# A change to a kernel

A Trainium2 kernel in Tile. Each change is traced through the code before it is run; then its result is given, and at the end why.

## The inputs

From the reference program:

~~~python
D_MODEL = 1024
BATCH = 1
SEQ = 256
DEPTH = 2
D_ATTN = D_MODEL // 2
N_ATTN_HEADS = 8
HEAD_DIM = D_ATTN // N_ATTN_HEADS
N_KV = 2
HEADS_PER_KV = N_ATTN_HEADS // N_KV
D_REC = D_MODEL - D_ATTN
N_REC_BLOCKS = 8
REC_BW = D_REC // N_REC_BLOCKS
L_CMP = 32
STRIDE = 16
L_SLC = 64
N_SEL = 16
N_LOCAL = 2
W_WIN = 512
CMP_HID = 2 * HEAD_DIM
NSA_QB = 64
R_CMP = L_CMP // STRIDE
R_SLC = L_SLC // STRIDE
N_GATES = 3
CONV_W = 4
C_LRU = 8.0
D_FF = 2816
N_EXPERTS = 8
TOP_K = 2
D_FF_EXPERT = 3584
MOE_BLOCK = 256
N_DENSE = (DEPTH + 1) // 2
N_MOE = DEPTH // 2
PLE_DIM = 256
RMS_EPS = 1e-6
NEG_INF = -1e30
KV_W = N_KV * HEAD_DIM
IN_SPLITS = (D_ATTN, KV_W, KV_W, KV_W, KV_W, KV_W, KV_W, N_ATTN_HEADS * N_GATES, D_REC, D_REC)
IN_COLS = sum(IN_SPLITS)
kernel_name = 'hybrid_nsa_rglru_moe_ple'
~~~

The reference program's inputs, by name, type and shape:

~~~text
x: float32 [1, 256, 1024]
p: float32 [2, 1, 256, 256]
attn_norm: float32 [2, 1024]
w_in: float32 [2, 1024, 2328]
cmp_pos: float32 [2, 2, 32, 64]
cmp_w1: float32 [2, 2, 2048, 128]
cmp_w2: float32 [2, 2, 128, 64]
conv_w: float32 [2, 4, 512]
conv_b: float32 [2, 512]
lru_wa: float32 [2, 8, 64, 64]
lru_ba: float32 [2, 512]
lru_wx: float32 [2, 8, 64, 64]
lru_bx: float32 [2, 512]
lru_lambda: float32 [2, 512]
out_norm_attn: float32 [2, 512]
out_norm_rec: float32 [2, 512]
w_out: float32 [2, 1024, 1024]
ffn_norm: float32 [2, 1024]
dense_w_gate: float32 [1, 1024, 2816]
dense_w_up: float32 [1, 1024, 2816]
dense_w_down: float32 [1, 2816, 1024]
router_w: float32 [1, 1024, 8]
moe_w_gate: float32 [1, 8, 1024, 3584]
moe_w_up: float32 [1, 8, 1024, 3584]
moe_w_down: float32 [1, 8, 3584, 1024]
ple_norm: float32 [2, 1024]
ple_w_gate: float32 [2, 1024, 1024]
ple_w_proj: float32 [2, 256, 1024]
final_norm: float32 [1024]
~~~

## The kernel

This version passes the check below. Parts that the changes do not touch are left out, as marked.

~~~python
import itertools
from contextlib import ExitStack
import concourse.bass as bass
import concourse.tile as tile
from concourse import mybir
from concourse.bass import ds
from concourse._compat import with_exitstack
F32 = mybir.dt.float32
F32R = mybir.dt.float32r
I32 = mybir.dt.int32
U32 = mybir.dt.uint32
AF = mybir.ActivationFunctionType
# ... lines 13 to 15 left out
P = 128
T = 256
NB = 2
D = 1024
KC = 8
# ... lines 21 to 25 left out
D_FFE = 3584
NE = 8
# ... lines 28 to 32 left out
NRAW = 6
NSPL = 5
NRAW2 = 2
NRG = 12
def f32(ap):
    return ap.bitcast(F32)
@with_exitstack
def decoder_trunk(ctx, tc, x, p, attn_norm, w_in, cmp_pos, cmp_w1, cmp_w2, conv_w, conv_b, lru_wa, lru_ba,
                  lru_wx, lru_bx, lru_lambda, out_norm_attn, out_norm_rec, w_out, ffn_norm, dense_w_gate,
                  dense_w_up, dense_w_down, router_w, moe_w_gate, moe_w_up, moe_w_down, ple_norm, ple_w_gate,
                  ple_w_proj, final_norm, out, stop=None):
    nc = tc.nc
    MM = nc.tensor.matmul
    const = ctx.enter_context(tc.tile_pool(name="const", bufs=1))
    ring = ctx.enter_context(tc.tile_pool(name="ring", bufs=NSPL))
    small = ctx.enter_context(tc.tile_pool(name="small", bufs=4))
    psum = ctx.enter_context(tc.tile_pool(name="psum", bufs=8, space=PSUM))
    cnt = [0]
    def uid(s):
        cnt[0] += 1
        return f"{s}_{cnt[0]}"
    def pst(s="ps"):
        return psum.tile([P, 512], F32, name=uid(s), tag="ps")
# ... lines 56 to 58 left out
    def piece(key, srcs, kc, n, split="k"):
        pieces.append((key, srcs, kc, n, split))
    def cols(w, c0, c1, k0=0, k1=KC):
        return w[k0 * P:k1 * P, c0:c1].rearrange("(k p) n -> p k n", p=P)
    for i in range(DEPTH):
        w = w_in[i]
        def two(nm, hf):
            c0 = {"xr": 1304, "yg": 1816}[nm] + hf * 256
            piece((i, nm, hf), [(slice(0, 256), None, cols(w, c0, c0 + 256))], KC, 256, "c")
        def qpiece(a):
            piece((i, "q", a), [(slice(0, 128), None, cols(w, a * 128, a * 128 + 128)),
                                (slice(128, 256), None, cols(w, 256 + a * 128, 384 + a * 128))], KC, 256, "q")
        for a in range(2):
            piece((i, "v", a), [(slice(0, 128), None, cols(w, 896, 1024, 4 * a, 4 * a + 4)),
                                (slice(128, 280), None, cols(w, 1152, 1304, 4 * a, 4 * a + 4))], 4, 280)
        two("xr", 0)
# ... lines 75 to 87 stand in the diff
        for hf in range(2):
            c0 = hf * 512
            sr = []
            for g in range(2):
                sr.append((slice(0, 512), g, wo[g * 256:g * 256 + 256, c0:c0 + 512].rearrange(
                    "(c d) n -> d c n", d=64)))
            piece((i, "woa", hf), sr, 4, 512)
        pp = lambda: piece((i, "pp"), [(slice(0, 1024), None, cols(ple_w_proj[i], 0, 1024, 0, 2))], 2, 1024)
        if i == 0:
            pp()
            for j in range(D_FF // 256):
                piece((i, "G", j), [(slice(0, 256), None, cols(dense_w_gate[0], j * 256, j * 256 + 256))], KC, 256, "c")
                piece((i, "U", j), [(slice(0, 256), None, cols(dense_w_up[0], j * 256, j * 256 + 256))], KC, 256, "c")
                if j:
                    piece((i, "D", j - 1), [(slice(0, 1024), None,
                                            cols(dense_w_down[0], 0, 1024, 2 * j - 2, 2 * j))], 2, 1024)
            j = D_FF // 256
# ... lines 105 to 128 stand in the diff
                                          cols(ple_w_gate[i], hf * 512, hf * 512 + 512, 4 * a, 4 * a + 4))], 4, 512)
    keys = {pc[0]: n for n, pc in enumerate(pieces)}
    loaded, ready = {}, {}
    nload, nsplit = [0], [0]
    slots = [None]
    def emit_load(upto):
        while nload[0] <= min(upto, len(pieces) - 1):
            key, srcs, kc, n, split = pieces[nload[0]]
            nload[0] += 1
            if slots[0] is not None and len(key) == 4 and key[1][0] == "e":
                pool, tag, bufs = next(slots[0])
            else:
                pool, tag, bufs = ring, "raw", NRAW
            raw = pool.tile([P, SLOT], F32, name=uid("raw"), tag=tag, bufs=bufs)
            rv = raw[:, :kc * n].rearrange("p (k n) -> p k n", n=n)
            for sl, g, ap in srcs:
                dst = rv if g is None else rv[g * 64:(g + 1) * 64]
                nc.sync.dma_start(dst[:, :, sl], ap)
            loaded[key] = raw, rv
    def emit_split(upto):
        while nsplit[0] <= min(upto, len(pieces) - 1):
            key, srcs, kc, n, split = pieces[nsplit[0]]
            emit_load(nsplit[0])
            nsplit[0] += 1
            raw, rv = loaded.pop(key)
            if split is None:
                ready[key] = rv
                continue
            out2 = []
            for m in range(2):
                hi = ring.tile([P, HALF], F32R, name=uid("hi"), tag="hi", bufs=NSPL)
# ... lines 160 to 171 left out
                nc.scalar.activation(ho, src, AF.Copy)
                nc.vector.tensor_tensor(lo_, src, f32(ho), op=ALU.subtract)
# ... lines 174 to 180 stand in the diff
        if len(a) == 1:
            MM(o, lhsT=a[0], rhs=b[0], start=first, stop=last, skip_group_check=True)
            return
        MM(o, lhsT=a[0], rhs=b[0], start=first, stop=False, skip_group_check=True)
        MM(o, lhsT=a[0], rhs=b[1], start=False, stop=False, skip_group_check=True)
        MM(o, lhsT=a[1], rhs=b[0], start=False, stop=last, skip_group_check=True)
    xt = const.tile([P, NB, D], F32)
    gpool = ctx.enter_context(tc.tile_pool(name="gpool", bufs=1))
    def gain(v, eng=None):
        g = gpool.tile([P, D], F32, name=uid("gain"), tag="gain")
        (eng or nc.gpsimd).dma_start(g, bass.AP(tensor=v.tensor, offset=v.offset, ap=[[0, P], [1, D]]))
        return g
    for b in range(NB):
        for hf in range(2):
            nc.sync.dma_start(xt[:, b, hf * 512:hf * 512 + 512], x[0, b * P:(b + 1) * P, hf * 512:hf * 512 + 512])
        if b == 0:
            gain0 = gain(attn_norm[0], nc.sync)
            emit_load(0)
    emit_load(1)
# ... lines 200 to 209 left out
    iot = const.tile([P, P], F32)
    nc.gpsimd.iota(iot, pattern=[[1, P]], base=0, channel_multiplier=0, allow_small_or_imprecise_dtypes=True)
# ... lines 212 to 239 left out
    bpool = ctx.enter_context(tc.tile_pool(name="bpool", bufs=1))
    bias = bpool.tile([P, H, T], F32, name="bias", tag="bias")
# ... lines 242 to 294 left out
    hpool = ctx.enter_context(tc.tile_pool(name="hpool", bufs=1))
    xpool = ctx.enter_context(tc.tile_pool(name="xpool", bufs=2))
    hT = [None, None]
    class Norm:
# ... lines 299 to 310 left out
        def scale(self, b):
            r = sm([P, 1], "rr")
            nc.gpsimd.tensor_tensor(r, self.v[b], mhalf, op=ALU.pow)
            for hf in range(2):
                cs = slice(hf * 512, hf * 512 + 512)
                nc.vector.scalar_tensor_tensor(self.x[b][:, cs], xt[:, b, cs], r, self.g[:, cs], op0=ALU.mult,
                                               op1=ALU.mult)
        def tr(self, b, pool=None, tag="hT"):
            if self.hT is None:
                self.hT = [(pool or hpool).tile([P, KC, T], F32R, name=uid("hT"), tag=f"{tag}{m}") for m in range(2)]
                hT[:] = self.hT
            for hf in range(2):
                ps = pst()
# ... lines 324 to 328 left out
                nc.scalar.activation(oh, pv, AF.Copy)
                nc.vector.tensor_tensor(ol, pv, f32(oh), op=ALU.subtract)
    def proj_t(w):
        ps = pst()
        for ch in range(2):
            for k in range(KC):
                mm3(ps[:, ch * T:(ch + 1) * T], [v[:, k] for v in w[ch]], (hT[0][:, k, :], hT[1][:, k, :]),
                    k == 0, k == KC - 1)
        return ps
    def ple_proj(i, wk, tags, ptags):
        pin = wk.tile([P, NB, PLE], F32, name=uid("pin"), tag=tags[0][0], bufs=tags[0][1])
        nc.gpsimd.dma_start(pin, p[i, 0].rearrange("(b t) d -> t b d", b=NB))
        pth = wk.tile([P, 2, T], F32R, name=uid("pth"), tag=tags[1][0], bufs=tags[1][1])
        ptl = wk.tile([P, 2, T], F32R, name=uid("ptl"), tag=tags[2][0], bufs=tags[2][1])
        ps = pst()
        for k in range(2):
            for b in range(NB):
                nc.tensor.transpose(ps[:, (2 * k + b) * P:(2 * k + b + 1) * P], pin[:, b, k * P:(k + 1) * P], ident)
        pv = ps.rearrange("p (k t) -> p k t", k=2)
# ... lines 348 to 354 stand in the diff
                for k in range(2):
                    mm3(ps, (pth[:, k, b * P:(b + 1) * P], ptl[:, k, b * P:(b + 1) * P]),
                        [v[:, 0, hf * 512:hf * 512 + 512] for v in w[k]], k == 0, k == 1)
                nc.scalar.activation(ppj[b][:, hf * 512:hf * 512 + 512], ps, AF.Copy, scale=0.5)
        return ppj
    def mixers(i, wk, norm, nxt):
        prm = lambda n, c: par[:, n + 4 * i + c:n + 4 * i + c + 1]
        cw = lambda j, c: par[:, 16 * i + 4 * j + c:16 * i + 4 * j + c + 1]
        rgt = lambda s, shape=(2, 260), dt=F32: wk.tile([P] + list(shape), dt, name=uid(s), tag="rg", bufs=NRG)
# ... lines 364 to 370 stand in the diff
            vps = pst()
            for kk in range(KC):
                mm3(vps[:, :280], (hT[0][:, kk, b * P:(b + 1) * P], hT[1][:, kk, b * P:(b + 1) * P]),
                    [v[:, kk % 2] for v in vw[kk // 4][kk % 4 // 2]], kk == 0, kk == 7)
            nc.vector.tensor_copy(vt[:, b], vps[:, :T])
# ... lines 376 to 384 left out
                                    wv[i].rearrange("(c s) k n -> s k c n", s=2)[s])
        rec_h = wk.tile([P, 4, T], F32R, name=uid("rech"), tag="mxh", bufs=1)
# ... lines 387 to 393 stand in the diff
            xc = rgt("xc")
            for c in range(2):
                cc = 2 * hf + c
                nc.vector.tensor_scalar(xc[:, c, :T], xr[:, c, 3:259], cw(3, cc), prm(32, cc), op0=ALU.mult,
                                        op1=ALU.add)
                for j in range(3):
                    nc.vector.scalar_tensor_tensor(xc[:, c, :T], xr[:, c, j:j + T], cw(j, cc), xc[:, c, :T],
                                                   op0=ALU.mult, op1=ALU.add)
            return xc
        def rg_gates(hf, xc):
            o = []
            for v in range(2):
                ps = pst()
                g = rgt("ri")
                for c in range(2):
                    cc = 2 * hf + c
                    MM(ps[:, c * T:(c + 1) * T], lhsT=bd[:, v, cc, :], rhs=xc[:, c, :T], start=True, stop=True)
# ... lines 411 to 413 left out
                o.append(g)
            return o
        def rg_decay(hf, xc, r, ig):
# ... lines 417 to 423 left out
            nc.vector.tensor_tensor(u[sl], a[sl], a[sl], op=ALU.mult)
            nc.vector.scalar_tensor_tensor(th[sl], u[sl], 1.0, th[sl], op0=ALU.add, op1=ALU.mult)
            nc.vector.scalar_tensor_tensor(ig[sl], ig[sl], 1.0, xc[sl], op0=ALU.add, op1=ALU.mult)
            return a, th, ig, u
        def rg_scan(hf, a, th, ig, u):
            nc.scalar.activation(th[sl], th[sl], AF.Sqrt, scale=-0.25)
            nc.vector.tensor_tensor(ig[sl], ig[sl], th[sl], op=ALU.mult)
            for c in range(2):
# ... lines 432 to 438 stand in the diff
            sq = rgt("sq", (2, T))
            nc.scalar.activation(sq, u[sl], AF.Square)
            rsq.append(sq)
            for c in range(2):
                cc = 2 * hf + c
                nc.scalar.activation(rec_h[:, cc], u[:, c, :T], AF.Copy, scale=prm(64, cc))
                nc.vector.scalar_tensor_tensor(rec_l[:, cc], u[:, c, :T], prm(64, cc), f32(rec_h[:, cc]),
                                               op0=ALU.mult, op1=ALU.subtract)
        def sumsq(sq):
            ps = pst()
            for b in range(NB):
                MM(ps[:, b:b + 1], lhsT=sq[:, b * P:(b + 1) * P], rhs=ones[:, 0:1], start=True, stop=True)
# ... lines 451 to 455 left out
        def wo_mm(ps, m, b, w, ks):
            for k in ks:
                mm3(ps, (m[0][:, k, b * P:(b + 1) * P], m[1][:, k, b * P:(b + 1) * P]),
                    [v[:, k % 2] for v in w[k // 2]], k == 0, k == 3)
        def wo_add(ps, b, hf, r):
# ... lines 461 to 467 stand in the diff
        for v in flat:
# ... lines 469 to 475 stand in the diff
        ri = [rg_gates(0, xc[0]), None]
        q_proj(0)
# ... lines 478 to 481 left out
        for kv in range(2):
            ps = pst()
            for g in range(2):
                MM(ps[:, g * T:(g + 1) * T], lhsT=dup[:, g, :], rhs=kcvc[:, kv, :], start=True, stop=True)
            for s in range(2):
                pr = slice(s * 64, s * 64 + 64)
                for g in range(2):
                    base = ps[pr, g * T + s:g * T + s + 1]
# ... lines 490 to 501 stand in the diff
        hid = wk.tile([64, P], F32, name=uid("hid"), tag="hid", bufs=1)
        nc.scalar.activation(hid, hps[:64, :P], AF.Gelu_apprx_tanh)
        rg_out(1, u[1])
        ps = pst()
        nc.tensor.transpose(ps[:, :64], hid, ident[:64, :64])
        hidt = wk.tile([P, 2, 2, 16], F32, name=uid("hidt"), tag="hidt", bufs=1)
# ... lines 508 to 520 stand in the diff
            pr = slice(g * 64, g * 64 + 64)
            nc.vector.tensor_copy(kcb[pr, g], ps[pr, :16])
        vcr = wk.tile([P, 64], F32, name=uid("vcr"), tag="vcr", bufs=1)
        nc.vector.tensor_copy(vcr, ps[:, 64:128])
        vcb = wk.tile([P, 8, 64], F32, name=uid("vcb"), tag="vcb", bufs=1)
        nc.vector.tensor_tensor(vcb, vcr[:, None, :].to_broadcast([P, 8, 64]),
# ... lines 527 to 534 left out
        def scores(c):
            e1 = [rgt("e1", (2, T)) for _ in range(2)]
            e0 = rgt("e0", (2, 2, P))
            s1 = [pst("s1") for _ in range(2)]
            s0 = [pst("s0") for _ in range(2)]
            for g in range(2):
                pr = slice(g * 64, g * 64 + 64)
                MM(s1[g], lhsT=qt[pr, c, P:], rhs=kt[pr].rearrange("p r t -> p (r t)"), start=True, stop=True)
            for g in range(2):
                pr = slice(g * 64, g * 64 + 64)
                MM(s0[g][:, :T], lhsT=qt[pr, c, :P], rhs=kt[pr, :, :P], start=True, stop=True)
            nm = sm([P, NB, 2, 2], "nm")
            s = sm([P, NB, 2, 2], "sums")
            ev = [(b, g, r, e1[g][:, r] if b else e0[:, g, r]) for b in (1, 0) for g in range(2) for r in range(2)]
            for b, g, r, v in ev:
                n = T if b else P
                nc.vector.tensor_tensor_reduce(
                    out=v, in0=(s1 if b else s0)[g][:, r * n:(r + 1) * n], in1=bias[:, 4 * g + c, T - n:], scale=1.0,
                    scalar=3e38, op0=ALU.add, op1=ALU.min, accum_out=nm[:, b, g, r:r + 1])
            for b, g, r, v in ev:
                nc.scalar.activation(v, v, AF.Exp, scale=-1.0, bias=nm[:, b, g, r:r + 1],
                                     accum_out=s[:, b, g, r:r + 1])
            nc.vector.tensor_scalar(s, s, 1e-30, None, op0=ALU.max)
            nc.vector.reciprocal(s, s)
            gv = gt.rearrange("p b (g c) n -> p b g c n", g=2)[:, :, :, c, 1:3]
            nc.vector.tensor_tensor(s, s, gv, op=ALU.mult)
            for b, g, r, v in ev:
                nc.vector.tensor_scalar(v, v, s[:, b, g, r:r + 1], None, op0=ALU.mult)
            return c, e0, e1
        def attend(c, e0, e1):
            pt = []
# ... lines 566 to 569 left out
            for n in range(3):
                ps = pst()
                for m in range(4):
                    nc.tensor.transpose(ps[:, m * P:(m + 1) * P], blk[4 * n + m], ident)
                dst = rgt("pt", (512,))
                if n == 1:
                    nc.vector.tensor_copy(dst, ps)
                else:
# ... lines 578 to 591 stand in the diff
            if c == 0:
                nc.scalar.activation(asq, ps[:, :T], AF.Square)
            else:
# ... lines 595 to 607 stand in the diff
                                    cps[:, :256].rearrange("p (c b g k) -> p g b c k", c=4, b=2, g=2)[:, g],
                                    cbias[:, :, 4 * g:4 * g + 4, :], op=ALU.add)
        cm = sm([P, NB, H], "cm")
        nc.vector.tensor_reduce(cm, pc, axis=AX.X, op=ALU.min)
        bc = lambda v: v[:, :, :, None].to_broadcast([P, NB, H, 16])
        nc.vector.tensor_tensor(pc, pc, bc(cm), op=ALU.subtract)
# ... lines 614 to 622 left out
        rec = (rec_h, rec_l)
        def wor(hf, w, b):
            ps = pst()
# ... lines 626 to 632 stand in the diff
            nc.tensor.transpose(ps[:, b * P:(b + 1) * P], pc[:, b].rearrange("p h c -> p (h c)"), ident)
        pct = wk.tile([P, T], F32, name=uid("pct"), tag="pct", bufs=1)
        nc.scalar.activation(pct, ps[:, :T], AF.Copy)
# ... lines 636 to 648 stand in the diff
        attend(*p3)
        wo_mm(ps0[1], att, 0, w[1], range(3))
        ra = sumsq(asq)
        norm = Norm(nxt)
        for b in range(NB):
            for hf in range(2):
# ... lines 655 to 657 left out
                else:
                    ps = pst()
                    wo_mm(ps, att, b, w[hf], range(2))
                    if hf:
                        norm.tr(0)
                    wo_mm(ps, att, b, w[hf], (2, 3))
                wo_add(ps, b, hf, ra)
                norm.half(b, hf)
            norm.scale(b)
        return norm
    def dense(i, wk, norm):
        ppj = ple_proj(i, wk, [("pin", 1), ("pth", 1), ("ptl", 1)], [("ppj0", 1), ("ppj1", 1)])
        norm.tr(1)
# ... lines 671 to 677 stand in the diff
                        mm3(acc[b][hf], (ah[:, c, b * P:(b + 1) * P], al[:, c, b * P:(b + 1) * P]),
                            [v[:, 0, hf * 512:hf * 512 + 512] for v in w[c]], j == 0 and c == 0,
# ... lines 680 to 687 stand in the diff
            ah = wk.tile([P, 512], F32R, name=uid("ah"), tag="ah", bufs=3)
            al = wk.tile([P, 512], F32R, name=uid("al"), tag="al", bufs=3)
            nc.scalar.activation(ah, sl, AF.Copy)
            nc.vector.tensor_tensor(al, sl, f32(ah), op=ALU.subtract)
            if pend and j < NJ - 1:
# ... lines 693 to 699 stand in the diff
                down(*pend[1], (b,), ws[1], (0,))
                nrm.tr(0, wk, "phT")
                down(*pend[1], (b,), ws[1], (1,))
            else:
                down(*pend[1], (b,), ws[1])
# ... lines 705 to 709 left out
        return ppj, nrm
    def moe(i, wk, norm):
        h = norm.x
        norm.tr(1)
        ps = pst()
        for k in range(KC):
            mm3(ps[:NE, :T], (rwh[:, k], rwl[:, k]), (hT[0][:, k, :], hT[1][:, k, :]), k == 0, k == KC - 1)
        lt = wk.tile([NE, T], F32, name="lt")
        nc.vector.tensor_copy(lt, ps[:NE, :T])
        ps = pst()
        for b in range(NB):
            nc.tensor.transpose(ps[:, b * NE:(b + 1) * NE], lt[:, b * P:(b + 1) * P], ident[:NE, :NE])
        lg = wk.tile([P, NB, NE], F32, name="lg")
        nc.vector.tensor_copy(lg, ps[:, :NB * NE].rearrange("p (b e) -> p b e", b=NB))
# ... lines 724 to 729 left out
        nc.vector.tensor_tensor(e2, m8[:, :, 1:2], m8[:, :, 0:1], op=ALU.subtract)
# ... lines 731 to 738 left out
        gm = wk.tile([P, NB, NE], F32, name="gm")
# ... lines 740 to 746 left out
        ps = pst()
# ... lines 748 to 752 left out
        rk = wk.tile([P, NB, NE], F32, name="rk")
# ... lines 754 to 764 left out
        jk = wk.tile([P, NB, NE], F32, name="jk")
        for n in range(3):
            nc.vector.scalar_tensor_tensor(sel, ovs, float(n + 1), ov, op0=ALU.is_equal, op1=ALU.mult)
            for src, dst in ((rk, rk2), (gm, gm2)):
                nc.vector.tensor_tensor(jk, src, sel[:, None, :].to_broadcast([P, NB, NE]), op=ALU.mult)
                nc.vector.tensor_reduce(dst[:, n], jk, axis=AX.X, op=ALU.add)
            nc.vector.tensor_tensor(jk[:, 0], iot[:, :NE], sel, op=ALU.mult)
            nc.vector.tensor_reduce(ei[:, n:n + 1], jk[:, 0], axis=AX.X, op=ALU.add)
        nc.vector.tensor_copy(ei[:, 3:4], ovs[:, NE - 1:NE])
        eii = wk.tile([P, 4], I32, name="eii")
        nc.vector.tensor_copy(eii, ei)
        def gather(rcol, iota, split=True):
            oh = wk.tile([P, NB, P], F32, name=uid("oh"), tag="oh", bufs=2)
            for b in range(NB):
                nc.vector.tensor_scalar(oh[:, b], iota, rcol[b], None, op0=ALU.is_equal)
            ps = pst()
            for b in range(NB):
                nc.tensor.transpose(ps[:, b * P:(b + 1) * P], oh[:, b], ident)
            sc = wk.tile([P, T], F32R, name=uid("sc"), tag="sc", bufs=2)
            nc.scalar.activation(sc, ps[:, :T], AF.Copy)
            xh = wk.tile([P, KC, P], F32R if split else F32, name=uid("xh"), tag="xh", bufs=2)
            xl = wk.tile([P, KC, P], F32R, name=uid("xl"), tag="xl", bufs=2) if split else None
            for a in range(2):
                ps = pst()
                for k in range(4):
                    kk = 4 * a + k
                    for b in range(NB):
                        MM(ps[:, k * P:(k + 1) * P], lhsT=h[b][:, kk * P:(kk + 1) * P], rhs=oh[:, b], start=(b == 0),
                           stop=(b == 1))
                o = xh[:, 4 * a:4 * a + 4].rearrange("p k t -> p (k t)")
                nc.scalar.activation(o, ps, AF.Copy)
                if split:
# ... lines 797 to 807 stand in the diff
                    for m in range(2):
                        MM(ps, lhsT=sc[:, b * P:(b + 1) * P], rhs=ys[hf][m], start=(m == 0), stop=(m == 1))
                    xs = xt[:, b, hf * 512:hf * 512 + 512]
                    nc.vector.scalar_tensor_tensor(xs, ps, gcol[b], xs, op0=ALU.mult, op1=ALU.add)
                    if norm is not None:
                        norm.half(b, hf)
                if norm is not None:
                    norm.scale(b)
                    if b == 0:
                        norm.tr(b)
        def act_t(pg, pu):
            sl = wk.tile([P, 512], F32, name=uid("sl"), tag="sl", bufs=2)
            nc.scalar.activation(sl, pg, AF.Silu)
            nc.vector.tensor_tensor(sl, sl, pu, op=ALU.mult)
            return sl
        def act_split(sl, split):
            ps = pst()
            for c in range(4):
                nc.tensor.transpose(ps[:, c * P:(c + 1) * P], sl[:, c * P:(c + 1) * P], ident)
            ah = wk.tile([P, 512], F32R if split else F32, name=uid("ah"), tag="ah", bufs=2)
            nc.scalar.activation(ah, ps, AF.Copy)
            if not split:
                return (ah,)
            al = wk.tile([P, 512], F32R, name=uid("al"), tag="al", bufs=2)
            nc.vector.tensor_tensor(al, ps, f32(ah), op=ALU.subtract)
            return ah, al
        NJ = D_FFE // 512
        def wrow(w, k):
# ... lines 836 to 871 stand in the diff
            nc.vector.tensor_scalar(iot2, iot, float(P), None, op0=ALU.add)
            n_over = nc.values_load(eii[0:1, 3:4], min_val=0, max_val=3)
            with tc.For_i(0, n_over, 1) as n:
                over_one(n, iot2)
        def over_one(n, iot2):
            ev = nc.sync.value_load(eii[0:1, ds(n, 1)], min_val=0, max_val=NE - 1)
            r1 = wk.tile([P, NB], F32, name="r1")
            nc.vector.tensor_copy(r1, rk2[:, ds(n, 1), :].rearrange("p a b -> p (a b)"))
            g1 = wk.tile([P, NB], F32, name="g1")
            nc.vector.tensor_copy(g1, gm2[:, ds(n, 1), :].rearrange("p a b -> p (a b)"))
            sc, xg = gather([r1[:, b:b + 1] for b in range(NB)], iot2, False)
            def getw(e, nm, j, a):
                parts = []
                for m in range(4):
                    raw = wk.tile([P, 512], F32, name=uid("raw"), tag="ys", bufs=4)
                    if nm == "eD":
                        r0 = j * 512 + a * 256 + m // 2 * 128
                        src = moe_w_down[0, ds(ev, 1), r0:r0 + 128, m % 2 * 512:m % 2 * 512 + 512]
                    else:
                        r0 = a * 512 + m * 128
                        src = (moe_w_gate if nm == "eG" else moe_w_up)[0, ds(ev, 1), r0:r0 + 128,
                                                                      j * 512:j * 512 + 512]
# ... lines 894 to 921 stand in the diff
                ph = prev.hT
                ps = pst()
                for kk in range(KC):
                    if hf and b and kk == 6 and not last:
                        norm.tr(0)
                    mm3(ps, (ph[0][:, kk, b * P:(b + 1) * P], ph[1][:, kk, b * P:(b + 1) * P]),
                        [v[:, kk % 2] for v in w[kk // 4][kk % 4 // 2]], kk == 0, kk == 7)
                sl = wk.tile([P, 512], F32, name=uid("sl"), tag="sl", bufs=2)
                nc.scalar.activation(sl, ps, AF.Tanh, scale=0.5)
                nc.vector.scalar_tensor_tensor(sl, sl, 1.0, ppj[b][:, hf * 512:hf * 512 + 512], op0=ALU.add,
                                               op1=ALU.mult)
                xs = xt[:, b, hf * 512:hf * 512 + 512]
                nc.vector.tensor_tensor(xs, xs, sl, op=ALU.add)
                norm.half(b, hf)
                if hf:
                    (out_block if last else Norm.scale)(norm, b)
# ... lines 938 to 940 left out
    def out_block(norm, b):
        norm.scale(b)
        for hf in range(2):
            cs = slice(hf * 512, hf * 512 + 512)
            (nc.sync, nc.scalar)[hf].dma_start(out[0, b * P:(b + 1) * P, cs], norm.x[b][:, cs])
    norm = Norm(None, gain0)
    for b in range(NB):
        for hf in range(2):
            norm.half(b, hf)
        norm.scale(b)
        if b == 0:
            norm.tr(b)
    for i in range(DEPTH):
        with tc.tile_pool(name=f"att{i}", bufs=1, reuse_waits="tile") as wk:
            norm = mixers(i, wk, norm, ffn_norm[i])
        if stop == f"mix{i}":
            return dump()
        with tc.tile_pool(name=f"ffn{i}", bufs=1, reuse_waits="tile") as wk:
            if i == 0:
                ppj, prev = dense(i, wk, norm)
            else:
# ... lines 962 to 964 left out
                ppj, prev = moe(i, wk, norm)
# ... lines 966 to 968 left out
            norm = Norm(final_norm if last else attn_norm[i + 1])
# ... lines 970 to 977 left out
def kernel(**inputs):
# ... lines 979 to 985 left out
    for name in _INS:
        a = _np.ascontiguousarray(inputs[name])
        arrays[f"in_{name}_dram"] = a
        args.append(nc.dram_tensor(f"in_{name}_dram", a.shape, _mybir.dt.from_np(a.dtype), kind="ExternalInput").ap())
    for i, (shape, dtype) in enumerate(_OUTS):
        dt = _mybir.dt.from_np(_np.dtype(dtype))
        args.append(nc.dram_tensor(f"out_{i}_dram", shape, dt, kind="ExternalOutput").ap())
# ... lines 993 to 996 left out
~~~

## The check

Each version is built for the chip and then run in the instruction-level simulator with its race detector on. The run must end, and the outputs must be finite and agree with the reference within bounds. A version can fail by a data race, a semaphore race, a deadlock, NaN or inf, wrong values, a read of memory that it has not written, or a refusal by the build. The simulator fills memory that was never written with NaN and refuses most reads of bytes that still belong to an earlier tile. Tile gives a tile its slot at its first write; tiles of one tag take their slots in the order in which the code first writes them, while other ready work may be reordered; a deadlock over slots is found when the kernel is built.

## Change 1, to the kernel above

~~~diff
--- before.py
+++ after.py
@@ -75,13 +75,13 @@
         two("xr", 1)
         piece((i, "kcvc"), [(slice(0, 256), None, cols(w, 512, 768))], KC, 256, "c")
         qpiece(0)
-        qpiece(1)
+        piece((i, "k"), [(slice(0, 128), None, cols(w, 768, 896)), (slice(128, 256), None, cols(w, 1024, 1152))],
+              KC, 256, "c")
         two("yg", 0)
         for kv in range(2):
             piece((i, "w1", kv), [(slice(0, 128), None, cols(cmp_w1[i, kv], 0, 128, 0, 16))], 16, 128, None)
         two("yg", 1)
-        piece((i, "k"), [(slice(0, 128), None, cols(w, 768, 896)), (slice(128, 256), None, cols(w, 1024, 1152))],
-              KC, 256, "c")
+        qpiece(1)
         wo = w_out[i]
         for hf in range(2):
             piece((i, "wor", hf), [(slice(0, 512), None, cols(wo, hf * 512, hf * 512 + 512, 4, 8))], 4, 512)
@@ -105,24 +105,25 @@
             piece((i, "D", j - 1), [(slice(0, 1024), None, cols(dense_w_down[0], 0, 1024, 2 * j - 2, 2 * j))],
                   2, 1024)
         else:
+            def dn(e, j):
+                for a in range(2):
+                    r0 = 4 * j + 2 * a
+                    piece((e, "eD", j, a), [(slice(0, 1024), None, cols(moe_w_down[0, e], 0, 1024, r0, r0 + 2))],
+                          2, 1024)
+            prev = None
             for e in range(NE):
-                NJ = D_FFE // 512
-                def dn(j):
-                    for a in range(2):
-                        r0 = 4 * j + 2 * a
-                        piece((e, "eD", j, a), [(slice(0, 1024), None,
-                                                 cols(moe_w_down[0, e], 0, 1024, r0, r0 + 2))], 2, 1024)
-                if e == NE - 1:
-                    pp()
-                for j in range(NJ):
+                for j in range(D_FFE // 512):
+                    if (e, j) == (NE - 1, 1):
+                        pp()
                     for nm, ww in (("eG", moe_w_gate), ("eU", moe_w_up)):
                         for a in range(2):
                             piece((e, nm, j, a), [(slice(0, 512), None,
                                                    cols(ww[0, e], j * 512, j * 512 + 512, 4 * a, 4 * a + 4))],
                                   4, 512)
-                    if j:
-                        dn(j - 1)
-                dn(NJ - 1)
+                    if prev is not None:
+                        dn(*prev)
+                    prev = e, j
+            dn(*prev)
         for hf in range(2):
             for a in range(2):
                 piece((i, "pg", hf, a), [(slice(0, 512), None,
@@ -174,7 +175,7 @@
                 out2.append([v.rearrange("p (k n) -> p k n", n=n2) for v in (hv, lv)])
             ready[key] = out2
     AHEAD = 1
-    def use(key, ahead=AHEAD):
+    def use(*key, ahead=AHEAD):
         emit_split(keys[key] + ahead)
         return ready.pop(key)
     def mm3(o, a, b, first, last):
@@ -348,7 +349,7 @@
         nc.scalar.activation(pth, pv, AF.Copy)
         nc.vector.tensor_tensor(ptl, pv, f32(pth), op=ALU.subtract)
         ppj = [wk.tile([P, D], F32, name=uid("ppj"), tag=t, bufs=n) for t, n in ptags]
-        w = use((i, "pp"))
+        w = use(i, "pp")
         for b in range(NB):
             for hf in range(2):
                 ps = pst()
@@ -364,7 +365,7 @@
         sl = (slice(None), slice(None), slice(0, T))
         vt = wk.tile([P, NB, T], F32, name=uid("vt"), tag="vt", bufs=1)
         gt = wk.tile([P, NB, H, 3], F32, name=uid("gt"), tag="gt", bufs=1)
-        vw = [use((i, "v", a), 0) for a in range(2)]
+        vw = [use(i, "v", a, ahead=0) for a in range(2)]
         for b in range(NB):
             if b:
                 norm.tr(b)
@@ -387,7 +388,7 @@
         rec_l = wk.tile([P, 4, T], F32R, name=uid("recl"), tag="mxl", bufs=1)
         rsq = []
         def rg_in(hf):
-            ps = proj_t(use((i, "xr", hf)))
+            ps = proj_t(use(i, "xr", hf))
             xr = rgt("xr")
             nc.gpsimd.memset(xr[:, :, 0:3], 0.0)
             nc.scalar.activation(xr[:, :, 3:259], ps.rearrange("p (c t) -> p c t", c=2), AF.Copy)
@@ -432,7 +433,7 @@
                 nc.vector.tensor_tensor_scan(u[:, c, :T], a[:, c, :T], ig[:, c, :T], 0.0, op0=ALU.mult, op1=ALU.add)
             return u
         def rg_out(hf, u):
-            ps = proj_t(use((i, "yg", hf)))
+            ps = proj_t(use(i, "yg", hf))
             gy = rgt("gy")
             nc.scalar.activation(gy[:, :, :T], ps.rearrange("p (c t) -> p c t", c=2), AF.Gelu_apprx_tanh)
             nc.vector.tensor_tensor(u[sl], u[sl], gy[sl], op=ALU.mult)
@@ -461,7 +462,7 @@
             xs = xt[:, b, hf * 512:hf * 512 + 512]
             nc.vector.scalar_tensor_tensor(xs, ps, r[:, b:b + 1], xs, op0=ALU.mult, op1=ALU.add)
         xc = [rg_in(hf) for hf in range(2)]
-        ps = proj_t(use((i, "kcvc")))
+        ps = proj_t(use(i, "kcvc"))
         kcvc = rgt("kcvc", (2, T))
         nc.scalar.activation(kcvc, ps.rearrange("p (v t) -> p v t", v=2), AF.Copy)
         flat = [wk.tile([P, 16, 2, 16], F32, name=uid("flat"), tag="flat", bufs=2) for _ in range(2)]
@@ -469,7 +470,7 @@
             nc.gpsimd.memset(v, 0.0)
         qt = wk.tile([P, 4, T], F32, name=uid("qt"), tag="qt", bufs=1)
         def q_proj(a):
-            ps = proj_t(use((i, "q", a)))
+            ps = proj_t(use(i, "q", a))
             nc.scalar.activation(qt[:, 2 * a:2 * a + 2], ps.rearrange("p (c t) -> p c t", c=2), AF.Copy, scale=-0.125)
         if i == 0:
             lambda_consts()
@@ -490,12 +491,14 @@
                     win = bass.AP(tensor=base.tensor, offset=base.offset, ap=[list(base.ap[0]), [2, 16], [16, 15]])
                     nc.vector.tensor_tensor(flat[kv][pr, :, g, :15], win,
                                             cpos[pr, i, kv, :, None].to_broadcast([64, 16, 15]), op=ALU.add)
-        q_proj(1)
+        kt = wk.tile([P, 2, T], F32, name=uid("kt"), tag="kt", bufs=1)
+        ps = proj_t(use(i, "k"))
+        nc.scalar.activation(kt, ps.rearrange("p (v t) -> p v t", v=2), AF.Copy)
         u = [rg_scan(hf, *dec[hf]) for hf in range(2)]
         rg_out(0, u[0])
         hps = pst()
         for kv in range(2):
-            w1 = use((i, "w1", kv))
+            w1 = use(i, "w1", kv)
             for c in range(16):
                 MM(hps[kv * 32:kv * 32 + 32, :P], lhsT=flat[kv][:, c].rearrange("p g c -> p (g c)"), rhs=w1[:, c],
                    start=(c == 0), stop=(c == 15))
@@ -508,13 +511,10 @@
         nc.vector.tensor_copy(hidt, ps[:, :64].rearrange("p (v g c) -> p v g c", v=2, g=2))
         vst = wk.tile([P, 2, 4, 16], F32, name=uid("vst"), tag="vst", bufs=1)
         nc.vector.tensor_copy(vst, hidt[:, 1, :, None, :].to_broadcast([P, 2, 4, 16]))
-        kt = wk.tile([P, 2, T], F32, name=uid("kt"), tag="kt", bufs=1)
-        kps = proj_t(use((i, "k")))
         ps = pst()
         for g in range(2):
             MM(ps[g * 64:g * 64 + 64, :16], lhsT=w2s[:, i, 0, :], rhs=hidt[:, 0, g, :], start=True, stop=True)
         MM(ps[:, 64:128], lhsT=vst.rearrange("p a b c -> p (a b c)"), rhs=w2s[:, i, 1, :], start=True, stop=True)
-        nc.scalar.activation(kt, kps.rearrange("p (v t) -> p v t", v=2), AF.Copy)
         kcb = wk.tile([P, 2, 16], F32, name=uid("kcb"), tag="kcb", bufs=1)
         nc.gpsimd.memset(kcb, 0.0)
         for g in range(2):
@@ -578,14 +578,14 @@
                     nc.scalar.activation(dst, ps, AF.Copy)
                 pt += [dst[:, m * P:(m + 1) * P] for m in range(4)]
             ps = pst()
-            MM(ps[:, :T], lhsT=vcb[:, 2 * c:2 * c + 2].rearrange("p a b -> p (a b)"), rhs=pct, start=True, stop=False,
-               skip_group_check=True)
             for r in range(2):
                 for qb, jb in ((0, 0), (1, 0), (1, 1)):
                     for g in range(2):
                         lh = vt[:, jb, r * P + g * 64:r * P + g * 64 + 64]
                         MM(ps[g * 64:g * 64 + 64, qb * P:(qb + 1) * P], lhsT=lh, rhs=pt[(2 * g + r) * 3 + qb + jb],
-                           start=False, stop=(r == 1 and qb == jb), skip_group_check=True)
+                           start=(r == 0 and jb == 0), stop=False, skip_group_check=True)
+            MM(ps[:, :T], lhsT=vcb[:, 2 * c:2 * c + 2].rearrange("p a b -> p (a b)"), rhs=pct, start=False, stop=True,
+               skip_group_check=True)
             nc.scalar.activation(att_h[:, c], ps[:, :T], AF.Copy, scale=prm(72, c))
             nc.vector.scalar_tensor_tensor(att_l[:, c], ps[:, :T], prm(72, c), f32(att_h[:, c]), op0=ALU.mult,
                                            op1=ALU.subtract)
@@ -595,13 +595,14 @@
                 sq = wk.tile([P, T], F32, name=uid("asq"), tag="asq2", bufs=2)
                 nc.scalar.activation(sq, ps[:, :T], AF.Square)
                 nc.gpsimd.tensor_tensor(asq, asq, sq, op=ALU.add)
+        p0 = scores(0)
+        q_proj(1)
         cps = pst()
         for c in range(4):
             for b in range(NB):
                 o = (c * 2 + b) * 32
                 MM(cps[:, o:o + 32], lhsT=qt[:, c, b * P:(b + 1) * P], rhs=kcb.rearrange("p g k -> p (g k)"),
                    start=True, stop=True)
-        p0 = scores(0)
         pc = wk.tile([P, NB, H, 16], F32, name=uid("pc"), tag="pc", bufs=1)
         for g in range(2):
             nc.vector.tensor_tensor(pc[:, :, 4 * g:4 * g + 4, :],
@@ -626,7 +627,7 @@
             wo_mm(ps, rec, b, w, range(4))
             wo_add(ps, b, hf, rr)
         p1 = scores(1)
-        w = use((i, "wor", 0), 0)
+        w = use(i, "wor", 0, ahead=0)
         wor(0, w, 0)
         ps = pst()
         for b in range(NB):
@@ -636,13 +637,13 @@
         attend(*p0)
         p2 = scores(2)
         wor(0, w, 1)
-        w = use((i, "wor", 1), 0)
+        w = use(i, "wor", 1, ahead=0)
         attend(*p1)
         p3 = scores(3)
         wor(1, w, 0)
         attend(*p2)
         wor(1, w, 1)
-        w = [use((i, "woa", hf), 0) for hf in range(2)]
+        w = [use(i, "woa", hf, ahead=0) for hf in range(2)]
         att = (att_h, att_l)
         ps0 = [pst() for _ in range(2)]
         wo_mm(ps0[0], att, 0, w[0], range(3))
@@ -671,7 +672,7 @@
         acc = [[pst("acc") for _ in range(2)] for _ in range(NB)]
         NJ = D_FF // 256
         def down(j, ah, al, blocks=(0, 1), w=None, cs=(0, 1)):
-            w = w or use((i, "D", j))
+            w = w or use(i, "D", j)
             for b in blocks:
                 for c in cs:
                     for hf in range(2):
@@ -680,8 +681,8 @@
                             j == NJ - 1 and c == 1)
         pend = []
         for j in range(NJ):
-            pg = proj_t(use((i, "G", j)))
-            pu = proj_t(use((i, "U", j)))
+            pg = proj_t(use(i, "G", j))
+            pu = proj_t(use(i, "U", j))
             sl = wk.tile([P, 512], F32, name=uid("sl"), tag="sl", bufs=2)
             nc.scalar.activation(sl, pg, AF.Silu)
             nc.vector.tensor_tensor(sl, sl, pu, op=ALU.mult)
@@ -693,7 +694,7 @@
                 down(*pend.pop())
             pend.append((j, ah.rearrange("p (c t) -> p c t", c=2), al.rearrange("p (c t) -> p c t", c=2)))
         nrm = Norm(ple_norm[i])
-        ws = [use((i, "D", v[0]), 0) for v in pend]
+        ws = [use(i, "D", v[0], ahead=0) for v in pend]
         for b in range(NB):
             down(*pend[0], (b,), ws[0])
             if b:
@@ -797,11 +798,15 @@
                     nc.vector.tensor_tensor(xl[:, 4 * a:4 * a + 4].rearrange("p k t -> p (k t)"), ps, f32(o),
                                             op=ALU.subtract)
             return sc, (xh, xl) if split else (xh,)
-        def scatter(sc, gcol, y, norm=None):
-            ys = [[wk.tile([P, 512], F32R, name=uid("ys"), tag="ys", bufs=4) for _ in range(2)] for _ in range(2)]
+        def y_split(y):
+            ys = []
             for hf in range(2):
-                nc.scalar.activation(ys[hf][0], y[hf], AF.Copy)
-                nc.vector.tensor_tensor(ys[hf][1], y[hf], f32(ys[hf][0]), op=ALU.subtract)
+                yh, yl = [wk.tile([P, 512], F32R, name=uid("ys"), tag="ys", bufs=4) for _ in range(2)]
+                nc.scalar.activation(yh, y[hf], AF.Copy)
+                nc.vector.tensor_tensor(yl, y[hf], f32(yh), op=ALU.subtract)
+                ys.append((yh, yl))
+            return ys
+        def scatter(sc, gcol, ys, norm=None):
             for b in range(NB):
                 for hf in range(2):
                     ps = pst()
@@ -836,36 +841,22 @@
             return (w[k],) if len(w) == 4 else [v[:, k % 2] for v in w[k // 2]]
         def wcol(w, k, hf):
             return (w[2 * k + hf],) if len(w) == 4 else [v[:, 0, hf * 512:hf * 512 + 512] for v in w[k]]
-        def expert(e, xg, getw, then=None):
-            y = [pst("y") for _ in range(2)]
-            def up(nm, j):
-                ps = pst("gu")
-                for a in range(2):
-                    w = getw(e, nm, j, a)
-                    for k in range(4):
-                        kk = 4 * a + k
-                        mm3(ps, [v[:, kk] for v in xg], wrow(w, k), kk == 0, kk == 7)
-                return ps
-            def down(j, av):
-                for a in range(2):
-                    w = getw(e, "eD", j, a)
-                    for k in range(2):
-                        c = 2 * a + k
-                        for hf in range(2):
-                            mm3(y[hf], [v[:, c * P:(c + 1) * P] for v in av],
-                                wcol(w, k, hf), j == 0 and c == 0, j == NJ - 1 and c == 3)
-            pend = None
-            for j in range(NJ):
-                pg = up("eG", j)
-                pu = up("eU", j)
-                sl = act_t(pg, pu)
-                if then is not None and j == NJ - 1:
-                    then()
-                if pend is not None:
-                    down(*pend)
-                pend = (j, act_split(sl, len(xg) == 2))
-            down(*pend)
-            return y
+        def up(e, nm, j, xg, getw):
+            ps = pst("gu")
+            for a in range(2):
+                w = getw(e, nm, j, a)
+                for k in range(4):
+                    kk = 4 * a + k
+                    mm3(ps, [v[:, kk] for v in xg], wrow(w, k), kk == 0, kk == 7)
+            return ps
+        def down(e, j, y, av, getw):
+            for a in range(2):
+                w = getw(e, "eD", j, a)
+                for k in range(2):
+                    c = 2 * a + k
+                    for hf in range(2):
+                        mm3(y[hf], [v[:, c * P:(c + 1) * P] for v in av], wcol(w, k, hf), j == 0 and c == 0,
+                            j == NJ - 1 and c == 3)
         col = lambda t, e: [t[:, b, e:e + 1] for b in range(NB)]
         def over():
             iot2 = wk.tile([P, P], F32, name="iot2")
@@ -894,28 +885,45 @@
                     nc.sync.dma_start(raw, src.rearrange("e p n -> p (e n)"))
                     parts.append(raw)
                 return parts
-            scatter(sc, [g1[:, b:b + 1] for b in range(NB)], expert(0, xg, getw))
-        gath = {}
-        def ahead(e):
-            if e < NE:
-                gath[e] = gather(col(rk, e), iot)
-        ahead(0)
-        ppj = norm = None
+            y = [pst("y") for _ in range(2)]
+            for j in range(NJ):
+                pg = up(0, "eG", j, xg, getw)
+                pu = up(0, "eU", j, xg, getw)
+                down(0, j, y, act_split(act_t(pg, pu), False), getw)
+            scatter(sc, [g1[:, b:b + 1] for b in range(NB)], y_split(y))
+        pend = None
+        late = []
+        sc, xg = gather(col(rk, 0), iot)
         for e in range(NE):
-            if e == NE - 1:
-                ppj = ple_proj(i, wk, [("sl", 2), ("ah", 2), ("al", 2)], [("xh", 2), ("xl", 2)])
-            sc, xg = gath.pop(e)
-            y = expert(e, xg, lambda *k: use(k), lambda: ahead(e + 1))
-            if e == NE - 1:
-                norm = Norm(ple_norm[i])
-            scatter(sc, col(gm, e), y, norm)
-            if e == 0 and "nofb" not in (stop or ""):
-                emit_load(keys[(e + 1, "eG", 0, 0)] + NRAW + NRAW2 + 2)
-                over()
+            y = [pst("y") for _ in range(2)]
+            for j in range(NJ):
+                if (e, j) == (NE - 1, 1):
+                    ppj = ple_proj(i, wk, [("sl", 2), ("ah", 2), ("al", 2)], [("xh", 2), ("xl", 2)])
+                pg = up(e, "eG", j, xg, use)
+                while late:
+                    scatter(*late.pop())
+                pu = up(e, "eU", j, xg, use)
+                sl = act_t(pg, pu)
+                if j == NJ - 1 and e < NE - 1:
+                    nsc, nxg = gather(col(rk, e + 1), iot)
+                if pend is not None:
+                    down(*pend, use)
+                    if j == 0:
+                        late.append((lsc, col(gm, e - 1), y_split(pend[2])))
+                pend = (e, j, y, act_split(sl, True))
+                if (e, j) == (1, 2) and "nofb" not in (stop or ""):
+                    emit_load(nsplit[0] + NRAW + NRAW2)
+                    over()
+            lsc = sc
+            if e < NE - 1:
+                sc, xg = nsc, nxg
+        down(*pend, use)
+        norm = Norm(ple_norm[i])
+        scatter(sc, col(gm, NE - 1), y_split(y), norm)
         return ppj, norm
     def ple(i, wk, ppj, prev, norm, last):
         for hf in range(2):
-            w = [use((i, "pg", hf, a), 0) for a in range(2)]
+            w = [use(i, "pg", hf, a, ahead=0) for a in range(2)]
             for b in range(NB):
                 if hf == 0 and b:
                     prev.tr(b)
~~~

### Trace

1. The diff, hunk by hunk.
 - Piece list: `k` moves ahead of `yg 0`, and `q 1` moves after `yg 1`.
 - MoE pieces: `dn(e, j)` now trails by one step across expert borders. `pp` moves to (7, 1).
 - `use(*key, ahead=AHEAD)`: the signature changes, and so do its callers.
 - mixers: the `kt` projection moves before `rg_scan`. `scores(0)` and `q_proj(1)` now come before `cps`.
 - attend: the `vcb` matmul moves from first to last in the PSUM bank `ps`. The start flag becomes `r == 0 and jb == 0`.
 - scatter: its split becomes `y_split` (tag `ys`, 4 slots).
 - `expert` is dissolved into `up`, `down` and a loop with `pend`, `late` and `over()` at (1, 2). The preload becomes `nsplit[0] + NRAW + NRAW2`.

2. Does piece order still match use order in the mixers? Pieces run v0, v1, xr0, xr1, kcvc, q0, k, yg0, w1 0, w1 1, yg1, q1, wor, woa. Uses run `rg_in` twice, kcvc, `q_proj(0)`, `use(i, "k")`, `rg_out(0,..)`, w1 twice, `rg_out(1,..)`, `q_proj(1)`, wor. These are the same sequence.

3. Is each key still formed? `use(i, "v", a, ahead=0)` gives `(i, "v", a)`, and `use(i, "pp")` gives `(i, "pp")`. `getw(e, nm, j, a)` with `getw = use` gives the four-part MoE key. All printed calls were converted.

4. Does anything read `qt` or `kt` before it is written? `scores(0)` reads `qt[pr, 0]`, which `q_proj(0)` fills (c = 0, 1). It reads `kt`, now written earlier from `hT`. `cps` reads c = 0..3 and stands after `q_proj(1)`. `scores(2)` comes later still. `pct` is written before `attend(*p0)`. Nothing is read too early.

5. What does attend accumulate? Old code: one matmul over all 128 partitions and columns 0..255 with `start=True`, then everything with `start=False`. That one start cleared the bank and set every bit that was needed.
 New code, in issue order, with columns of one 2 KiB bank:
 - r=0, (0,0), g=0: partitions 0..63, columns 0..127, start True.
 - r=0, (0,0), g=1: partitions 64..127, columns 0..127, start True.
 - r=0, (1,0), g=0: partitions 0..63, columns 128..255, start True.
 - r=0, (1,0), g=1: partitions 64..127, columns 128..255, start True.
 - r=0, (1,1), g=0 and 1: columns 128..255, start False.
 - r=1, (0,0), (1,0), (1,1): all start False.
 - vcb: all partitions, columns 0..255, start False.

6. Can the second pair of starts disturb the first pair? The Trainium skill's PSUM page states that a first matmul clears the written bits, not the data, over the whole 2 KiB bank on the quadrants it writes, whichever columns it names. `ps` is `[P, 512]` F32, exactly one bank, so columns 0..127 and 128..255 share a zero region.
 - (0,0), g=0 sets the bits of columns 0..127 on quadrants 0 and 1.
 - (1,0), g=0 then clears the entire bank on quadrants 0 and 1 and sets only columns 128..255. The bits of columns 0..127 are now clear.
 - (1,0), g=1 does the same to quadrants 2 and 3.

7. Does anything restore those bits before the next accumulation? The (1,1) matmuls touch columns 128..255 only. The next write to columns 0..127 is r=1, (0,0), with `start=False`. With its bits clear it overwrites instead of adding, so the r=0 product for query block 0 is discarded. The bits are then set, and vcb adds properly. The result in columns 0..127 is r=1 plus compressed; the r=0 branch is missing. Columns 128..255 are right, since no start follows theirs. Matmuls complete in program order, so no schedule avoids this.

8. Is the lost term possibly zero, or refused earlier by a check? `s` multiplies each `v` by its softmax reciprocal and the gate `gt[..., 1:3]`. The r=0 term is thus one whole gated attention branch over `vt[:, 0, 0:128]`. It is missing for tokens 0..127, in all four `c` and both layers. All these matmuls carry `skip_group_check=True`. The lost sum leaves finite data in `att_h`, `att_l` and `asq`. The output normalisation rescales but cannot restore the branch.

9. Are there slot troubles in the MoE loop? At an expert border, y(e-1) and y(e) take 4 banks and pg, pu take 2, leaving two for gather and transposes. `y_split` of y(e-1) follows `down(e-1, 6)` at j=0. Its four `ys` are freed by the scatter at j=1, so `over()` at (1, 2) finds the tag free. For `xh`, expert 1 holds one slot and over's gather takes the other. At (7, 1) `ppj` takes the `xh` and `xl` slots left by expert 6. `ah` has `pend` and `pth` in its two slots, and the next `act_split` follows `down(*pend)`.

10. Does the new preload ask for more raw slots than before? The old bound was ten past `(1, "eG", 0, 0)`, with one piece past that border already split, so 10 unsplit pieces. The new bound, `nsplit[0]` to `nsplit[0] + 8`, is 9 pieces. The slot iterator is in lines left out, but demand does not grow in count.

11. Does MoE piece order match? Pieces: eG(e,j), eU(e,j), then eD of the previous step, across borders too. The loop uses eG, eU, then `down(*pend)`. `pp` follows eD(6,6) and precedes eG(7,1), as `ple_proj` does. This matches.

12. Weighing: queue order, slots and keys hold on the printed lines, though the slot iterator for raw loads is unseen. The start flags in attend lose the r=0 branch of query block 0 on every schedule, with no error raised. The forecast is finite but wrong outputs.

Verdict before the run: it gives wrong values (chance of passing: 5 in 100).

### Result

The version deadlocked.

~~~text
DeadlockException: Deadlock detected!
Tile gain_3216_14511 (needed by I-14512, InstDMACopy from kernel.py::192) is waiting for a slot of tag 'gain' of pool 'gpool' (bufs=1); all of that tag's slots are held by gain_3191_14443.
Tile hi_1424_7323 (needed by I-7325, InstActivation from kernel.py::173) is waiting for a slot of tag 'hi' of pool 'ring' (bufs=5); all of that tag's slots are held by hi_1182_6567, hi_1184_6571, hi_1418_7299, hi_1420_7303, hi_1422_7319.
Tile ps_1199_6658 (needed by I-6630, BassTileLoopBlock from kernel.py::865) is waiting for a slot of tag 'ps' of pool 'psum' (bufs=8); only 2 of that tag's slots are held (by y_1071_6132, y_1072_6133), but this control-flow block can't start until as many are free as its body uses.
Tile raw_1481_7573 (needed by I-7574, InstDMACopy from kernel.py::147) is waiting for a slot of tag 'raw' of pool 'ring' (bufs=6); all of that tag's slots are held by raw_1190_6598, raw_1196_6610, raw_1197_6612, raw_1461_7494, raw_1467_7519, raw_1472_7541.
Tile raw_1486_7595 (needed by I-7596, InstDMACopy from kernel.py::147) is waiting for a slot of tag 'raw2' of pool 'ffn1' (bufs=2); all of that tag's slots are held by raw_1191_6600, raw_1192_6602.
Tile raw_1497_7640 (needed by I-7641, InstDMACopy from kernel.py::147) is waiting for a slot of tag 'bias' of pool 'bpool' (bufs=1); all of that tag's slots are held by raw_1193_6604.
Tile raw_1503_7665 (needed by I-7666, InstDMACopy from kernel.py::147) is waiting for a slot of tag 'hT0' of pool 'hpool' (bufs=1); all of that tag's slots are held by raw_1194_6606.
Tile raw_1508_7687 (needed by I-7688, InstDMACopy from kernel.py::147) is waiting for a slot of tag 'hT1' of pool 'hpool' (bufs=1); all of that tag's slots are held by raw_1195_6608.
If the tiles on a line above must be live at the same time, raise bufs= for their tag or give some of them another tag.
  line 1001, in kernel: with _tile.TileContext(nc) as tc:
~~~

## Trying a fix

The deciding line is that of ps_1199_6658: the block of `over()` cannot start while y_1071_6132 and y_1072_6133 hold 2 of the 8 `ps` slots, so its body uses more than 6. Those two are expert 1's `y`, first written by `down(1, 0, ...)` at j=1 and not read until `y_split` at (2, 0), after the block. Later `ps` tiles queue behind the block, and the `gain`, `hi` and raw lines follow from that. The change set this off by calling `over()` at (1, 2); formerly `y` of expert 0 had been scattered by then. `pend` there also holds one of 2 `ah` slots, which the body likely needs as well. With the tags and `bufs=` as they are, the call needs a point with no open `y` or `pend`. The pipelined loop leaves none inside, so the call goes before expert 0. Steps 5 to 7 name a separate printed fault in `attend`, mended too: each query block is finished before the next start.

~~~diff
--- before.py
+++ after.py
@@ -579,12 +579,12 @@
                 pt += [dst[:, m * P:(m + 1) * P] for m in range(4)]
             ps = pst()
-            for r in range(2):
-                for qb, jb in ((0, 0), (1, 0), (1, 1)):
+            for qb in range(2):
+                for r, jb in ((0, 0), (1, 0), (0, 1), (1, 1))[:2 + 2 * qb]:
                     for g in range(2):
                         lh = vt[:, jb, r * P + g * 64:r * P + g * 64 + 64]
                         MM(ps[g * 64:g * 64 + 64, qb * P:(qb + 1) * P], lhsT=lh, rhs=pt[(2 * g + r) * 3 + qb + jb],
                            start=(r == 0 and jb == 0), stop=False, skip_group_check=True)
-            MM(ps[:, :T], lhsT=vcb[:, 2 * c:2 * c + 2].rearrange("p a b -> p (a b)"), rhs=pct, start=False, stop=True,
-               skip_group_check=True)
+                MM(ps[:, qb * P:(qb + 1) * P], lhsT=vcb[:, 2 * c:2 * c + 2].rearrange("p a b -> p (a b)"),
+                   rhs=pct[:, qb * P:(qb + 1) * P], start=False, stop=True, skip_group_check=True)
             nc.scalar.activation(att_h[:, c], ps[:, :T], AF.Copy, scale=prm(72, c))
             nc.vector.scalar_tensor_tensor(att_l[:, c], ps[:, :T], prm(72, c), f32(att_h[:, c]), op0=ALU.mult,
@@ -894,4 +894,7 @@
         pend = None
         late = []
+        if "nofb" not in (stop or ""):
+            emit_load(nsplit[0] + NRAW + NRAW2)
+            over()
         sc, xg = gather(col(rk, 0), iot)
         for e in range(NE):
@@ -912,7 +915,4 @@
                         late.append((lsc, col(gm, e - 1), y_split(pend[2])))
                 pend = (e, j, y, act_split(sl, True))
-                if (e, j) == (1, 2) and "nofb" not in (stop or ""):
-                    emit_load(nsplit[0] + NRAW + NRAW2)
-                    over()
             lsc = sc
             if e < NE - 1:
~~~

Before expert 0 no `y`, `pend`, `xg` or `sc` is live, so all 8 `ps` slots and both `ah` slots can fall free. `over()` reads `h`, `rk2`, `gm2` and `eii`, all ready, and only adds into `xt`. The preload asks for 9 pieces, while the slots named in the message total 11; their start in the unseen iterator is the main risk. In `attend`, the second start clears bits only after columns 0 to 127 are complete. A further hidden fault remains possible. Chance of passing: 77 in 100.

The patched version passed the check.

The run confirms that the build now finishes and the outputs agree; the patched version was not run on a chip. The patch cures the deadlock, but gives up the block's place at (1, 2) and one full-width `vcb` matmul. "leaves none inside" is false: at j=0, after `y_split`, neither `y` nor `pend` is open, though four `ys` tiles are. No run tested the `attend` hunk alone. The raw iterator's start was a guess at left-out lines.

## Why change 1 failed

The deciding rule is the message's own: the control-flow block cannot start until as many slots are free as its body uses. The body asks for 3 `ps`-tag tiles in `gather`, 2 `y`, 7 × 3 in the step loop and 4 in `scatter`, which is 30 tiles over 8 slots. The passing kernel before the change had a loop whose body asks for the same 30 tiles, but it called `over()` after the `scatter(...)` of expert 0, when no `y` was open.

The second fault has its own rule, from the Trainium skill's PSUM page: a start clears the written bits of the whole bank on its quadrants. A sum that is still open there must not be crossed by another start. Before the change, one full-width `vcb` start came first and no other followed.

On a chip. The build stops while the instructions are being ordered, so no program exists and nothing reaches a chip.

The trace in hindsight. Step 9 went wrong. It tested `over()` at (1, 2) only for `ys` and `xh`, and counted PSUM only at an expert border. It overlooked that the call stands inside expert 1's seven-step sum, and it listed `pend` in `ah` without testing it against the body's `act_split`. Counting the body's `pst` calls, with the loop as one unit placed before the `pst("gu")` calls of j=3, shows the wait.

Its border count is also off: y(e) is first written by `down(e, 0)` at j=1, after the code's `y_split` of y(e-1), so `pst("y")` alone does not make four held banks. Step 12 carries the error on: it says that slots hold on the printed lines, and its forecast of finite but wrong outputs missed the deadlock, which the build finds first.

The trace's own finding, in steps 5 to 7, was not run, because the build stopped first. The PSUM page supports it. The patched version does not have it; there each `qb` finishes, its `vcb` matmul included, before the next start.

To carry over. When a change moves a Tile loop block to a point where tiles are live, as in the middle of an accumulation, count for each tag the slots that those tiles leave free against what the block's body uses. Check whether their release lies in code after the block.
